# A change to a kernel

A Trainium2 kernel in raw Bass. Each change is traced through the code before it is run; then its result is given, and at the end why.

## The inputs

From the reference program:

~~~python
D_MODEL = 1024
BATCH = 1
SEQ = 512
DEPTH = 1
D_PLE = 256
D_MIX = 2 * D_MODEL
GM_WIDTH = D_MIX // 2
GM_HEADS = 8
GM_HEAD_DIM = GM_WIDTH // GM_HEADS
GM_CHUNK = 128
SSD_WIDTH = D_MIX - GM_WIDTH
SSD_HEAD_DIM = 64
SSD_HEADS = SSD_WIDTH // SSD_HEAD_DIM
SSD_GROUPS = 2
SSD_HEADS_PER_GROUP = SSD_HEADS // SSD_GROUPS
SSD_STATE = 128
SSD_CONV = 4
SSD_CHUNK = 128
D_FF = 4 * D_MODEL
EPS = 1e-6
GM_COLS = 2 * GM_WIDTH
SSD_CONV_CH = SSD_WIDTH + 2 * SSD_GROUPS * SSD_STATE
SSD_COLS = SSD_WIDTH + SSD_CONV_CH + SSD_HEADS
D_IN_PROJ = GM_COLS + SSD_COLS
kernel_name = "hybrid_gmlp_ssd_parallel_heads"
_drawn_inputs = setup_inputs
def setup_inputs(seed: int = 0) -> dict:
    key = jax.random.key(seed)
    ks = jax.random.split(key, 24)
    f32 = jnp.float32
    nrm = lambda k, shape, scale: jax.random.normal(k, shape, f32) * scale
    gain = lambda k, shape: 1.0 + 0.05 * jax.random.normal(k, shape, f32)
    dt_init = jnp.exp(jax.random.uniform(ks[14], (DEPTH, SSD_HEADS), f32,
                                         np.log(1e-3).astype(np.float32), np.log(1e-1).astype(np.float32)))
    return {
        "x": jax.random.normal(ks[0], (BATCH, SEQ, D_MODEL), f32),
        "p": jax.random.normal(ks[1], (DEPTH, BATCH, SEQ, D_PLE), f32),
        "norm_mix_g": gain(ks[2], (DEPTH, D_MODEL)),
        "w_in": nrm(ks[3], (DEPTH, D_MODEL, D_IN_PROJ), D_MODEL ** -0.5),
        "gm_v_norm_g": gain(ks[4], (DEPTH, GM_WIDTH)),
        "gm_ws": nrm(ks[5], (DEPTH, GM_HEADS, GM_CHUNK, GM_CHUNK), GM_CHUNK ** -0.5),
        "gm_bs": gain(ks[6], (DEPTH, GM_HEADS, GM_CHUNK)),
        "gm_out_norm_g": gain(ks[7], (DEPTH, GM_WIDTH)),
        "ssd_conv_w": nrm(ks[8], (DEPTH, SSD_CONV, SSD_CONV_CH), SSD_CONV ** -0.5),
        "ssd_conv_b": nrm(ks[9], (DEPTH, SSD_CONV_CH), 0.02),
        "ssd_dt_bias": dt_init + jnp.log(-jnp.expm1(-dt_init)),
        "ssd_a_log": jnp.log(jax.random.uniform(ks[10], (DEPTH, SSD_HEADS), f32, 1.0, 16.0)),
        "ssd_d": gain(ks[11], (DEPTH, SSD_HEADS)),
        "ssd_norm_g": gain(ks[12], (DEPTH, SSD_WIDTH)),
        "w_out": nrm(ks[13], (DEPTH, D_MIX, D_MODEL), D_MIX ** -0.5),
        "norm_mlp_g": gain(ks[15], (DEPTH, D_MODEL)),
        "w_ff1": nrm(ks[16], (DEPTH, D_MODEL, D_FF), D_MODEL ** -0.5),
        "w_ff2": nrm(ks[17], (DEPTH, D_FF, D_MODEL), D_FF ** -0.5),
        "ple_norm_g": gain(ks[18], (DEPTH, D_MODEL)),
        "w_ple_gate": nrm(ks[19], (DEPTH, D_MODEL, D_MODEL), D_MODEL ** -0.5),
        "w_ple_proj": nrm(ks[20], (DEPTH, D_PLE, D_MODEL), D_PLE ** -0.5),
        "final_norm_g": gain(ks[21], (D_MODEL,)),
    }
def setup_inputs(seed=0):
    import zlib
    import numpy as np
    out = dict(_drawn_inputs(seed))
    spreads = {}
    factors = {'gm_v_norm_g': 4.006, 'ssd_conv_b': 3.87, 'ple_norm_g': 25.791, 'gm_bs': 5.083}
    for name, (base, spread) in spreads.items():
        noise = np.random.default_rng([zlib.crc32(name.encode()), seed]).standard_normal(out[name].shape)
        drawn = base * np.exp(spread * noise) if base else spread * noise
        out[name] = __import__('jax').numpy.asarray(drawn.astype(out[name].dtype))
    for name, factor in factors.items():
        out[name] = (out[name] * factor).astype(out[name].dtype)
    return out
~~~

## The kernel

This version passes the check below. Parts that the changes do not touch are left out, as marked.

~~~python
from contextlib import ExitStack
import concourse.bass as bass
from concourse import mybir
P = 128
F32 = mybir.dt.float32
F32R = mybir.dt.float32r
# ... lines 7 to 13 stand in the diff
TILES = (2, 3, 0, 1)
UNITS = 4
STEPS = 30
FORMS = 11
PRODUCTS = ("B11", "T3", "T2", "T1", "T4", "B21", "B22")
A_FORMS = ("A11", "S3", "S2", "S1", "A22", "A12", "S4")
QUARTER = {"T3": 0, "T1": 0, "B12": 0, "B11": 1, "T2": 1, "T4": 1, "B21": 2, "B22": 3}
SUMS = ("T3", "T2", "T1", "T4")
def build_layer(nc, a, out):
    _, SEQ, D = a["x"].shape
    NS = SEQ // P
    KT = D // P
    W = a["gm_v_norm_g"].shape[1]
# ... lines 27 to 29 left out
    RG = R // G2
# ... lines 31 to 35 left out
    w_in = a["w_in"][0].rearrange("(k p) n -> p k n", p=P)
# ... lines 37 to 40 left out
    w_ple = a["w_ple_proj"][0].rearrange("(k p) n -> p k n", p=P)
    x_dram = a["x"][0].rearrange("(s p) n -> p s n", p=P)
    out_dram = out[0].rearrange("(s p) n -> p s n", p=P)
    p_dram = a["p"][0, 0].rearrange("(s p) n -> p s n", p=P)
    with ExitStack() as ctx:
        def sb(name, shape, dt=F32, where=ctx):
            return where.enter_context(nc.sbuf_tensor(name, shape, dt))
        def sem(name):
            return ctx.enter_context(nc.semaphore(name))
        h = sb("h", [P, NS, D])
        with ExitStack() as early:
            w_raw = sb("w_raw", [P, 4, 2, 512], where=early)
# ... lines 53 to 64 left out
        quarter = [sb(f"quarter{i}", [P, 4, 512]) for i in range(2)]
        ring = {0: form("ring0", 4, 512)}
        ring[2] = form("ring2", 4, 512)
        ring[1] = form("ring1", 4, 512)
# ... lines 69 to 72 left out
        tmp = sb("tmp", [P, 4, 512])
# ... lines 74 to 77 left out
            p_hi = sb("p_hi", [P, 2, SEQ], F32R, where=early)
            p_lo = sb("p_lo", [P, 2, SEQ], F32R, where=early)
# ... lines 80 to 85 left out
            lm = sb("lm", [P, RG, P], where=early)
# ... lines 87 to 100 left out
        ident = sb("ident", [P, P])
        upper = sb("upper", [P, P])
        after = sb("after", [P, P])
        ones = sb("ones", [P, P])
        eps = sb("eps", [P, 1])
        rows = sb("rows", [P, P])
        cols = sb("cols", [P, 68])
# ... lines 108 to 131 left out
        acc = ctx.enter_context(nc.psum_tensor("acc", [P, 4, 512], F32))
        side = ctx.enter_context(nc.psum_tensor("side", [P, 4, 512], F32))
        cs_dram = nc.dram_tensor("cs_dram", [NS * R, P], F32, kind="Internal").ap()
        ple_dram = nc.dram_tensor("ple_dram", [NS, P, D], F32, kind="Internal").ap()
        w_landed = [sem(f"w_landed{i}") for i in range(4)]
        hi_ready = sem("hi_ready")
        lo_ready = sem("lo_ready")
        acc_full = sem("acc_full")
        act_evac = sem("act_evac")
        dve_evac = sem("dve_evac")
        side_full = [sem(f"side_full{i}") for i in range(4)]
        side_free = [sem(f"side_free{i}") for i in range(4)]
# ... lines 144 to 147 left out
        p_landed = sem("p_landed")
# ... lines 149 to 168 left out
        ya_mul, yb_mul = sem("ya_mul"), sem("yb_mul")
# ... lines 170 to 172 left out
        yt_hi, pt_hi = sem("yt_hi"), sem("pt_hi")
        f1_landed = [[sem(f"f1_landed{i}{p}") for p in range(2)] for i in range(3)]
        q_landed = [[sem(f"q_landed{i}{p}") for p in range(2)] for i in range(4)]
        ff_step = sem("ff_step")
        form_hi, form_lo = sem("form_hi"), sem("form_lo")
        t_landed = [[sem(f"t_landed{i}{p}") for p in range(2)] for i in range(2)]
        relu_done, hid_raw = sem("relu_done"), sem("hid_raw")
        s_raw, hid_hi, hid_lo = sem("s_raw"), sem("hid_hi"), sem("hid_lo")
        h_added, h_last = sem("h_added"), sem("h_last")
        ple_stored = [sem(f"ple_stored{i}") for i in range(NS)]
# ... lines 183 to 186 left out
        f_rstd_ready = sem("f_rstd_ready")
# ... lines 188 to 194 stand in the diff
                kind[b] = "pair_act"
            elif X <= b < U:
# ... lines 197 to 199 left out
        before = {b: 4 * sum(kind[c][-3:] == kind[b][-3:] for c in range(b)) for b in kind}
        def emptied(b, s, shift=0):
            return (act_evac if kind[b].endswith("act") else dve_evac), before[b] + s + 1 + shift
        def last_user(b, s):
            pair, prev = kind[b].startswith("pair"), kind[b - 1].startswith("pair") if b else False
            if pair:
                if s >= 2:
# ... lines 207 to 213 stand in the diff
            if t < 17:
                plan.append((("xs", t - 9), (t - 9) % 2))
# ... lines 216 to 227 left out
        for j in range(8):
# ... lines 229 to 232 left out
            if j % 4 < 3:
                plan.append((("state", j), 0))
# ... lines 235 to 241 stand in the diff
        for name, bank in plan:
            fills[name] = (bank, order[bank])
            order[bank] += 1
        def wait_full(eng, name):
            bank, n = fills[name]
            eng.wait_ge(side_full[bank], n + 1)
            return side[:, bank, :]
        def wait_filled(eng, name):
            bank, n = fills[name]
            eng.wait_ge(side_full[bank], n + 1)
        def wait_free(eng, name):
            bank, n = fills[name]
            eng.wait_ge(side_free[bank], n + 1)
# ... lines 255 to 259 left out
        def f1_use(n):
            return sum(m % 3 == n % 3 and m % FORMS < 4 for m in range(n + 1))
        def product_end(u, name):
# ... lines 263 to 268 stand in the diff
        LAST_ADDS = ("B11 above", "B11 right", "T1 right", "T1 left", "C21", "C12")
# ... lines 270 to 274 left out
        def _(sp):
            def piece(b, p, src, dst, shift=0):
                if not (isinstance(b, int) and b == 0):
                    sp.wait_ge(lo_ready, 4 * (b - 1) + p + 1 + shift)
                sp.dma_start(dst, src).then_inc(w_landed[p], 16)
# ... lines 280 to 287 left out
                sp.dma_start(gain[:, slot, :], g.partition_broadcast(P)).then_inc(gain_landed[slot], 16)
# ... lines 289 to 308 stand in the diff
            sp.dma_start(d_skip[:], a["ssd_d"][0].partition_broadcast(P)).then_inc(small_landed, 16)
            sp.wait_ge(dtb_zero, 1)
            sp.dma_start(dt_b[0:R, :], a["ssd_dt_bias"][0].rearrange("(p o) -> p o", o=1)).then_inc(small_landed, 16)
            sp.dma_start(w_dt[:], w_in[:, :, 4 * W + 512:4 * W + 512 + R]).then_inc(small_landed, 16)
# ... lines 313 to 326 left out
            load_rows(OUT + 1, w_out, 4)
            for s in range(NS):
# ... lines 329 to 347 stand in the diff
                                 ).then_inc(f1_landed[n % 3][p], 16)
            def load_quarter(u, name):
                i = QUARTER[name]
                if u:
# ... lines 352 to 360 stand in the diff
                    sp.dma_start(quarter[i][:, 2 * p:2 * p + 2, :], w_ff2[:, k:k + 2, 512 * col:512 * col + 512]
                                 ).then_inc(q_landed[i][p], 16)
            def reload_b12(u):
                for p in range(2):
                    sum_landed(sp, u, "T2", p)
                    sp.wait_ge(form_lo, form_count(u, "T3", p))
# ... lines 367 to 370 left out
# ... lines 371 to 379 stand in the diff
# ... lines 380 to 411 left out
        def _(pool):
# ... lines 413 to 422 left out
# ... lines 423 to 429 stand in the diff
                    pool.wait_ge(v_sum, s - 1)
                pool.tensor_tensor(tmp[:, 2 * (s % 2):2 * (s % 2) + 2, :].rearrange("p a n -> p (a n)"),
# ... lines 432 to 467 left out
            def t_add(u, name, p):
# ... lines 469 to 481 left out
                else:
                    pool.wait_ge(form_lo, form_count(u, "T2", p))
                    pool.wait_ge(q_landed[2][p], 16 * (u + 1))
                    src = quarter[2][at]
# ... lines 486 to 492 left out
        def _(act):
# ... lines 494 to 500 stand in the diff
                elif b >= 2:
                    act.wait_ge(acc_full, 4 * (b - 1))
                n = 1 if b == PLE else 2
                act.activation(w_hi[:, half, 2 * p:2 * p + n, :], w_raw[:, p, 0:n, :], ACT.Copy).then_inc(hi_ready, 1)
            def sums(n, s):
# ... lines 506 to 511 left out
                else:
                    if n == 1:
                        act.wait_ge(*emptied(OUT + 3, s))
                    else:
                        act.wait_ge(h_added, add_count(UNITS - 1, "T4" if s < 2 else "B22"))
# ... lines 517 to 524 stand in the diff
# ... lines 525 to 528 left out
            def xt_evac(n, s):
                hi = a_hi if n == 0 else b_hi
                for q in range(2):
                    bank = wait_full(act, ("xt", n, s, q))
                    if n == 2 and s == 0 and q == 0:
                        act.wait_ge(ff_step, STEPS * (UNITS - 1) + 16)
                    c = s if n < 2 else TILES[s]
                    act.activation(hi[:, 4 * q:4 * q + 4, c * P:c * P + P],
                                   bank.rearrange("p (k n) -> p k n", k=4), ACT.Copy).then_inc(xt_hi, 1)
# ... lines 538 to 547 left out
            def split_form(n, p):
                u, j = divmod(n, FORMS)
                at = (slice(None), slice(2 * p, 2 * p + 2))
                hi, raw, _ = ring[n % 3]
                if j < 4:
                    act.wait_ge(f1_landed[n % 3][p], 16 * f1_use(n))
                    src = raw[at]
                else:
                    name = PRODUCTS[j - 4]
                    src = quarter[QUARTER[name]][at]
                    if name in SUMS:
                        sum_landed(act, u, name, p)
                    else:
                        act.wait_ge(q_landed[QUARTER[name]][p], 16 * (u + 1))
                    act.wait_ge(ff_step, form_end(n - 3))
                act.activation(hi[at], src, ACT.Copy).then_inc(form_hi, 1)
            def relu(u, i):
                n = 8 * u + i
                act.wait_ge(ff_step, STEPS * u + (5 + i if i < 4 else 9 + i))
                if n >= 2:
# ... lines 568 to 574 stand in the diff
                if i == 0 and u:
                    act.wait_ge(s_raw, 7 * u)
                if i == 4 and u:
                    act.wait_ge(ff_step, product_end(u - 1, "B21"))
                dst = a1[:, i, :] if i < 4 else a2[1][:, i - 4, :]
                act.activation(dst, tmp[:, i % 2, :], ACT.Square).then_inc(hid_raw, 1)
            def split_a(u, name):
                if name == "A11":
                    act.wait_ge(hid_raw, 8 * u + 4)
                    act.activation(a11_hi[:], a1[:, :, 0:256], ACT.Copy).then_inc(hid_hi, 1)
                elif name[0] == "A":
                    k = 0 if name == "A2a" else 2
                    act.wait_ge(hid_raw, 8 * u + 8)
# ... lines 588 to 596 stand in the diff
# ... lines 597 to 599 left out
                act.activation(lm[:], seg[:, j % 2], ACT.Exp).then_inc(exp_done, 1)
            def load_seg(j):
# ... lines 602 to 607 left out
                act.dma_start(seg[:, j % 2].rearrange("p r n -> p (r n)"),
                              cs_dram[row:row + RG, :].rearrange("r n -> (r n)").partition_broadcast(P)
# ... lines 610 to 631 stand in the diff
# ... lines 632 to 639 left out
                if 10 <= t < 18:
# ... lines 641 to 646 stand in the diff
# ... lines 647 to 692 left out
                if t == 35:
                    act.wait_ge(m_ssq_ready, 8)
                    act.activation(m_rms[:, 4:8], m_ssq[:, 4:8], ACT.Sqrt, bias=eps[:], scale=2.0 / W
# ... lines 696 to 708 stand in the diff
                        act.wait_ge(silu_done, i - 1)
                    act.activation(conv[:, i % 2, :], acc[:, s, :], ACT.Copy, scale=cols[:, 36 + i:37 + i]
                                   ).then_inc(conv_begun, 1)
                    act.wait_ge(*emptied(b, s))
# ... lines 713 to 716 left out
                    else:
# ... lines 718 to 731 stand in the diff
                act.wait_ge(yb_mul, 4 + i + 1)
# ... lines 733 to 739 left out
# ... lines 740 to 774 stand in the diff
                    for p in range(2):
                        split_form(n + 1, p)
# ... lines 777 to 855 left out
        def _(dve):
            def split_lo(b, p):
                half = b % 2 if b < GATE else 1 - b % 2
                dve.wait_ge(hi_ready, 4 * b + p + 1)
                n = 1 if b == PLE else 2
                dve.tensor_tensor(w_lo[:, half, 2 * p:2 * p + n, :], w_raw[:, p, 0:n, :],
                                  w_hi[:, half, 2 * p:2 * p + n, :].bitcast(F32), ALU.subtract).then_inc(lo_ready, 1)
            def normed(n, s):
                i = 4 * n + s
                dve.wait_ge(rms_ready, i + 1)
                dve.reciprocal(rstd[:, i:i + 1], rms[:, i:i + 1]).then_inc(rstd_ready, 1)
                dve.wait_ge(rstd_ready, i + 1)
                slot, use = ((0, 1), (0, 3), (1, 3))[n]
                c = s if n < 2 else TILES[s]
                if s == 0:
                    dve.wait_ge(gain_landed[slot], 16 * use)
                if n == 0:
                    dst = h[:, s, :]
                else:
                    dst = tmp[:, 2 * (s % 2):2 * (s % 2) + 2, :].rearrange("p a n -> p (a n)")
                dve.scalar_tensor_tensor(dst, h[:, c, :], rstd[:, i:i + 1], gain[:, slot, :], ALU.mult, ALU.mult
                                         ).then_inc(xn_ready, 1)
            def xt_evac(n, s):
                hi, lo = (a_hi, a_lo) if n == 0 else (b_hi, b_lo)
                c = s if n < 2 else TILES[s]
                for q in range(2):
                    name = ("xt", n, s, q)
                    bank = side[:, fills[name][0], :]
                    dve.wait_ge(xt_hi, 8 * n + 2 * s + q + 1)
                    at = (slice(None), slice(4 * q, 4 * q + 4), slice(c * P, c * P + P))
                    dve.tensor_tensor(lo[at], bank.rearrange("p (k n) -> p k n", k=4), hi[at].bitcast(F32),
                                      ALU.subtract).then_inc(side_free[fills[name][0]], 1)
# ... lines 888 to 896 left out
            def add_group(b, s):
                dve.wait_ge(acc_full, 4 * b + s + 1)
# ... lines 899 to 903 left out
# ... lines 904 to 920 stand in the diff
# ... lines 921 to 928 left out
            def mask_cb(j):
# ... lines 930 to 935 left out
# ... lines 936 to 945 stand in the diff
# ... lines 946 to 953 left out
                    freed(dve.tensor_copy(cols[:], bank[:, 0:68]), "cols")
# ... lines 955 to 1028 left out
                                                 ALU.mult, ALU.mult).then_inc(ya_norm, 1)
# ... lines 1030 to 1036 stand in the diff
                        dst = conv[:, i % 2, k:SEQ]
                        ins = dve.scalar_tensor_tensor(dst, acc[:, s, 0:SEQ - k], w, dst, ALU.mult, ALU.add)
# ... lines 1039 to 1062 left out
                    if 9 <= t < 13:
                        hv = h[:, t - 9, :].rearrange("p (g n) -> p g n", g=GH)
# ... lines 1065 to 1071 stand in the diff
                            wait_free(dve, ("mix", head))
                    c0 = 512 * (b - U)
                    hv = h[:, s, c0:c0 + 512]
                    dve.tensor_tensor(hv, hv, tmp[:, s, :], ALU.mult).then_inc(ya_mul, 1)
# ... lines 1076 to 1091 left out
            yt_evac(0, 2, 2)
# ... lines 1093 to 1112 stand in the diff
                    if b == OUT and s % 2:
# ... lines 1114 to 1134 stand in the diff
                else:
# ... lines 1136 to 1172 left out
            def h_finish(what):
                src, hq, op = {
# ... lines 1175 to 1179 left out
                else:
                    dve.wait_ge(ff_step, product_end(UNITS - 1, what[0:3].strip()))
                    dve.wait_ge(h_added, add_count(UNITS - 1, "T3 above" if what[0] == "B" else "T2"))
# ... lines 1183 to 1194 stand in the diff
                    for p in range(2):
                        split_form(n + 1, p)
# ... lines 1197 to 1289 left out
                                      ).then_inc(out_dve, 1)
        @block.tensor
        def _(pe):
            def banks_free(b, s):
                if b:
                    pe.wait_ge(*emptied(*last_user(b, s)))
            def split_ready(b, p):
                pe.wait_ge(lo_ready, 4 * b + p + 1)
            def product(dst, st, mv, start, stop):
                pe.matmul(dst, st[0], mv[0], start=start, stop=False)
                pe.matmul(dst, st[0], mv[1], start=False, stop=False)
                return pe.matmul(dst, st[1], mv[0], start=False, stop=stop)
            def group_rows(b, s, act_hl, between=None):
                banks_free(b, s)
# ... lines 1304 to 1310 stand in the diff
                    at = (slice(None), k, slice(s * P, s * P + P))
                    ins = product(acc[:, s, :], [t[at] for t in act_hl],
                                  [t[:, b % 2, k, :] for t in (w_hi, w_lo)], k == 0, k == KT - 1)
                ins.then_inc(acc_full, 1)
# ... lines 1315 to 1322 left out
            def group_pair(b, s, act_hl, k0, nk=4, between=None):
                banks_free(b, s)
                for n in range(2):
                    if between and n == 1:
                        between()
                    for k in range(nk):
# ... lines 1329 to 1336 stand in the diff
                ins.then_inc(acc_full, 1)
            def open_bank(name):
                bank, n = fills[name]
                if n:
                    pe.wait_ge(side_free[bank], n)
# ... lines 1342 to 1344 left out
            def turn(name, src):
                bank = open_bank(name)
                for i in range(4):
                    ins = pe.transpose(bank[:, i * P:i * P + P], src(i), ident[:])
                filled(ins, name)
            def turn_norm(n, s):
                pe.wait_ge(xn_ready, 4 * n + s + 1)
                if n == 2 and s == 0:
                    pe.wait_ge(h_last, len(LAST_ADDS))
                src = h[:, s, :] if n == 0 else tmp[:, 2 * (s % 2):2 * (s % 2) + 2, :].rearrange("p a n -> p (a n)")
                for q in range(2):
                    turn(("xt", n, s, q), lambda i: src[:, (4 * q + i) * P:(4 * q + i + 1) * P])
            A, B = (a_hi, a_lo), (b_hi, b_lo)
# ... lines 1358 to 1372 stand in the diff
# ... lines 1373 to 1445 left out
                if t >= 34:
                    if t == 34:
                        pe.wait_ge(ya_norm, NS)
                    for k in (2 * (t - 34), 2 * (t - 34) + 1):
# ... lines 1450 to 1456 stand in the diff
                        for q in range(2):
                            wait_free(pe, ("yt", 2 + q, s))
                    def second_half(tiles):
# ... lines 1460 to 1489 stand in the diff
                    elif e == 0 and u:
                        pe.wait_ge(h_added, add_count(u - 1, "B21" if i < 2 else "B22"))
                    elif e == 0:
                        pe.wait_ge(*emptied(PLE, 3 - i // 2))
# ... lines 1494 to 1500 stand in the diff
                n = FORMS * u + 4 + m
                hi, _, lo = ring[n % 3]
# ... lines 1503 to 1518 left out
                for i in range(2):
                    if between and i:
                        between()
                    for k in range(4):
                        if i == 0 and k % 2 == 0:
                            pe.wait_ge(form_lo, 2 * n + k // 2 + 1)
# ... lines 1525 to 1533 stand in the diff
# ... lines 1534 to 1579 left out
~~~

## The check

Each version is built for the chip and then run in the instruction-level simulator with its race detector on. The run must end, and the outputs must be finite and agree with the reference within bounds. A version can fail by a data race, a semaphore race, a deadlock, NaN or inf, wrong values, a read of memory that it has not written, or a refusal by the build. The simulator fills memory that was never written with NaN and refuses most reads of bytes that still belong to an earlier tile.

## Change 1, to the kernel above

~~~diff
--- before.py
+++ after.py
@@ -7,7 +7,8 @@
 ALU = mybir.AluOpType
 ACT = mybir.ActivationFunctionType
 AX = mybir.AxisListType
-V, X, BC, U, Z, OUT, PLE, GATE = 0, 2, 4, 5, 7, 9, 13, 14
+PLE, V, X, BC, U, Z, OUT, GATE = 0, 1, 3, 5, 6, 8, 10, 14
+MIX = 4 * V
 EPS = 1e-6
 WARM = 10
 OUT_DVE = 640
@@ -188,7 +189,7 @@
         out_act, out_dve = sem("out_act"), sem("out_dve")
         out_done = sem("out_done")
         kind = {}
-        for b in range(PLE + 1):
+        for b in range(GATE):
             if b in (OUT, OUT + 1, OUT + 2, OUT + 3):
                 kind[b] = "pair_dve"
             elif b == PLE:
@@ -207,7 +208,8 @@
                     return b, s - 2
                 return b - 1, (s + 2 if prev else 2 * s + 1)
             return b - 1, (2 + s // 2 if prev else s)
-        plan = [(("xt", 0, s, q), (2 * s + q) % 4) for s in range(NS) for q in range(2)]
+        plan = [(("pt", i), i) for i in range(2)]
+        plan += [(("xt", 0, s, q), (2 + 2 * s + q) % 4) for s in range(NS) for q in range(2)]
         plan += [("cols", 2)]
         plan += [(("ws", i), i) for i in range(2)]
         for t in range(9, 20):
@@ -235,7 +237,6 @@
         plan += [(("yt", 0, s), (0, 2, 3, 0)[s]) for s in range(NS)]
         plan += [(("yt", 1, s), (s + 1) % 4) for s in range(NS)]
         plan += [(("yt", 2 + q, s), (2 * s + q) % 4) for s in range(NS) for q in range(2)]
-        plan += [(("pt", k), k) for k in range(2)]
         plan += [(("xt", 1, s, q), (2 * s + q) % 4) for s in range(NS) for q in range(2)]
         plan += [(("xt", 2, j, q), (2 * j + q) % 4) for j in range(NS) for q in range(2)]
         fills, order = {}, [0] * 4
@@ -263,6 +264,8 @@
             return STEPS * u + 16 + 2 * PRODUCTS.index(name) + 2
         def form_count(u, name, p):
             return 2 * (FORMS * u + 4 + PRODUCTS.index(name)) + p + 1
+        def hid_bank(u, i):
+            return (i + (2 if u else 0)) % 4
         def sum_landed(eng, u, name, p):
             eng.wait_ge(t_landed[QUARTER[name]][p], 16 * (2 * u + (1 if name in ("T3", "T2") else 2)))
         ADDS = ("T3 right", "T3 above", "T2", "T4", "B21", "B22")
@@ -289,20 +292,28 @@
             def load_x(s):
                 sp.dma_start(h[:, s, :], x_dram[:, s, :]).then_inc(x_landed[s], 16)
             def first_piece(p):
-                piece(0, p, w_in[:, 2 * p:2 * p + 2, W:W + 512], w_raw[:, p])
+                piece(V, p, w_in[:, 2 * p:2 * p + 2, W:W + 512], w_raw[:, p])
+            sp.dma_start(lm[:].rearrange("p (s k) n -> p s (k n)", s=NS), p_dram).then_inc(p_landed, 16)
+            for p in range(4):
+                piece(PLE, p, w_ple[:, p % 2, 512 * (p // 2):512 * (p // 2) + 512], w_raw[:, p, 0, :])
             load_x(0)
             load_gain(a["norm_mix_g"][0], 0)
-            for p in range(3):
+            for p in range(2):
                 first_piece(p)
             load_x(1)
-            first_piece(3)
+            for p in range(2, 4):
+                first_piece(p)
             load_x(2)
             load_x(3)
+            for s in range(NS):
+                sp.wait_ge(*emptied(PLE, s))
+                sp.dma_start(ple_dram[s], y[:, s, :]).then_inc(ple_stored[s], 16)
             load_k(V + 1, w_in, W + 512)
             cw = a["ssd_conv_w"][0].rearrange("k (i p) -> (k i) p", p=P)
             sp.dma_start(rows[0:48, :], cw).then_inc(rows_landed, 16)
             sp.dma_start(rows[48:60, :], a["ssd_conv_b"][0].rearrange("(i p) -> i p", p=P)).then_inc(rows_landed, 16)
             sp.dma_start(rows[60:68, :], a["gm_bs"][0]).then_inc(rows_landed, 16)
+            sp.wait_ge(ple_stored[0], 16)
             sp.dma_start(y[:, 0:1, :].rearrange("p a (g s) -> p (a g) s", g=GH),
                          a["gm_ws"][0].rearrange("g t s -> t g s")).then_inc(ws_landed, 16)
             sp.dma_start(a_log[:], a["ssd_a_log"][0].partition_broadcast(P)).then_inc(small_landed, 16)
@@ -329,19 +340,15 @@
                 wait_filled(sp, ("yt", 1, s))
                 sp.dma_start(h[:, s, :], x_dram[:, s, :]).then_inc(x_landed[s], 16)
             load_rows(OUT + 2, w_out, 8)
-            sp.wait_ge(yb_mul, 8)
-            sp.dma_start(tmp[:, 0:2, :].rearrange("p a (b n) -> p (a b) n", b=2), p_dram).then_inc(p_landed, 16)
             load_rows(OUT + 3, w_out, 12)
             sp.wait_ge(yb_norm, 8)
-            for p in range(4):
-                piece(PLE, p, w_ple[:, p // 2, 512 * (p % 2):512 * (p % 2) + 512], w_raw[:, p, 0, :])
             def load_f1(n):
                 u, e = divmod(n, FORMS)
                 b, kh = 2 * u + e // 2, e % 2
                 if n >= 3:
                     sp.wait_ge(ff_step, form_end(n - 3))
                 else:
-                    sp.wait_ge(acc_full, 4 * (OUT + 4) if n < 2 else 4 * (PLE + 1))
+                    sp.wait_ge(acc_full, 4 * (OUT + 3) if n < 2 else 4 * (OUT + 4))
                 for p in range(2):
                     k = 4 * kh + 2 * p
                     sp.dma_start(ring[n % 3][1][:, 2 * p:2 * p + 2, :], w_ff1[:, k:k + 2, 512 * b:512 * b + 512]
@@ -352,9 +359,9 @@
                     last = {0: "T1", 1: "T4", 2: "B21", 3: "B22"}[i]
                     sp.wait_ge(form_lo, form_count(u - 1, last, 1))
                 elif i < 2:
-                    sp.wait_ge(lo_ready, 4 * (PLE + 1))
-                else:
-                    sp.wait_ge(acc_full, 4 * (PLE + 1))
+                    sp.wait_ge(lo_ready, 4 * (OUT + 4))
+                else:
+                    sp.wait_ge(acc_full, 4 * (OUT + 4))
                 row, col = int(name[1]) - 1, int(name[2]) - 1
                 for p in range(2):
                     k = 8 * u + 4 * row + 2 * p
@@ -371,9 +378,6 @@
             load_f1(1)
             load_quarter(0, "B12")
             load_quarter(0, "B11")
-            for s in range(NS):
-                sp.wait_ge(*emptied(PLE, s))
-                sp.dma_start(ple_dram[s], y[:, s, :]).then_inc(ple_stored[s], 16)
             load_f1(2)
             load_quarter(0, "B22")
             load_quarter(0, "B21")
@@ -423,7 +427,7 @@
             for t in (wdt_hl, wdt_h):
                 pool.memset(t[:].bitcast(F32), 0.0).then_inc(wdt_zero, 1)
             for s in range(NS):
-                pool.wait_ge(act_evac, 4 + s + 1)
+                pool.wait_ge(act_evac, 4 * (V + 1) + s + 1)
                 if s < 2:
                     pool.wait_ge(xn_ready, 3 + s)
                 else:
@@ -494,7 +498,9 @@
             def split_hi(b, p):
                 half = b % 2 if b < GATE else 1 - b % 2
                 act.wait_ge(w_landed[p], 16 * (b + 1))
-                if b == GATE:
+                if b == V + 1:
+                    act.wait_ge(acc_full, 4 * V)
+                elif b == GATE:
                     act.wait_ge(ff_step, product_end(UNITS - 1, "T4"))
                 elif b > GATE:
                     act.wait_ge(ff_step, STEPS * UNITS)
@@ -517,8 +523,7 @@
                     if s >= 2:
                         wait_filled(act, ("xt", n, s - 2, 1))
                     elif n == 1:
-                        for q in range(2):
-                            wait_filled(act, ("pt", q))
+                        act.wait_ge(yb_mul, 8)
                     else:
                         act.wait_ge(hid_raw, 8 * UNITS)
                 act.activation(junk.rearrange("p a n -> p (a n)"), h[:, s if n < 2 else TILES[s], :], ACT.Square,
@@ -568,7 +573,7 @@
                     act.wait_ge(hid_raw, n - 1)
                 else:
                     wait_filled(act, ("xt", 1, 2 + i, 1))
-                act.activation(tmp[:, i % 2, :], acc[:, (i + 2) % 4, :], ACT.Relu).then_inc(relu_done, 1)
+                act.activation(tmp[:, i % 2, :], acc[:, hid_bank(u, i), :], ACT.Relu).then_inc(relu_done, 1)
             def square(u, i):
                 n = 8 * u + i
                 act.wait_ge(relu_done, n + 1)
@@ -588,9 +593,6 @@
                     act.activation(a2[0][:, k:k + 2, :], a2[1][:, k:k + 2, :], ACT.Copy).then_inc(hid_hi, 1)
                 else:
                     act.wait_ge(s_raw, 7 * u + {"S3": 1, "S1": 5, "S2": 6, "S4": 7}[name])
-                    if u == 0 and name in ("S1", "S2"):
-                        for s in range(NS):
-                            act.wait_ge(ple_stored[s], 16)
                     hi, raw, _ = s_form[int(name[1])]
                     act.activation(hi[:], raw[:], ACT.Copy).then_inc(hid_hi, 1)
             def exp_seg(j):
@@ -610,22 +612,31 @@
                               ).then_inc(seg_landed[j % 2], 16)
             act.wait_ge(eps_ready, 1)
             act.activation(early_rms[:], eps[:], ACT.Sqrt).then_inc(sqrt_loaded, 1)
+            for i in range(2):
+                act.activation(p_hi[:, i, :], wait_full(act, ("pt", i)), ACT.Copy).then_inc(pt_hi, 1)
+            for p in range(4):
+                split_hi(PLE, p)
             sums(0, 0)
-            split_hi(0, 0)
-            xt_evac(0, 0)
-            split_hi(0, 1)
-            split_hi(0, 2)
-            sums(0, 1)
-            split_hi(0, 3)
-            xt_evac(0, 1)
-            sums(0, 2)
-            sums(0, 3)
+            for s in range(4):
+                if s == 1:
+                    sums(0, 1)
+                if s == 2:
+                    xt_evac(0, 0)
+                    sums(0, 2)
+                if s == 3:
+                    xt_evac(0, 1)
+                    sums(0, 3)
+                split_hi(V, s)
+                act.wait_ge(acc_full, 4 * PLE + s + 1)
+                i = 2 * (s % 2)
+                act.activation(y[:, s, :].rearrange("p (a n) -> p a n", a=2), acc[:, i:i + 2, :],
+                               ACT.Copy).then_inc(act_evac, 1)
             seg_at = {18: 0, 19: 1}
             seg_at.update({17 + 2 * j: j for j in range(2, 8)})
-            for t in range(4 * OUT):
-                b, s = divmod(t, 4)
-                if 1 <= t < 3:
-                    xt_evac(0, t + 1)
+            for t in range(4 * (OUT - V)):
+                b, s = V + t // 4, t % 4
+                if t < 2:
+                    xt_evac(0, t + 2)
                 if t >= 22 and t % 2 == 0:
                     exp_seg((t - 20) // 2)
                 if t == 17:
@@ -641,6 +652,8 @@
                     bank = wait_full(act, ("xs", t - 10))
                     if t == 10:
                         wait_free(act, ("ws", 1))
+                        for s_ in range(1, NS):
+                            act.wait_ge(ple_stored[s_], 16)
                     ins = act.activation(y[:, :, (t - 10) * P:(t - 10) * P + P],
                                          bank.rearrange("p (c n) -> p c n", c=NS), ACT.Copy)
                     freed(ins, ("xs", t - 10))
@@ -696,13 +709,13 @@
                                    ).then_inc(m_rms_ready, 1)
                 if t == 19:
                     exp_seg(0)
-                act.wait_ge(acc_full, t + 1)
+                act.wait_ge(acc_full, 4 * b + s + 1)
                 if b < X:
                     if t < 4:
                         wait_filled(act, ("xt", 0, s, 1))
-                    act.activation(h[:, s, 512 * b:512 * b + 512], acc[:, s, :], ACT.Gelu).then_inc(act_evac, 1)
+                    act.activation(h[:, s, 512 * (b - V):512 * (b - V) + 512], acc[:, s, :], ACT.Gelu).then_inc(act_evac, 1)
                 elif b < U:
-                    i = t - 4 * X
+                    i = 4 * (b - X) + s
                     if i == 0:
                         wait_free(act, "cols")
                     if i >= 2:
@@ -718,14 +731,14 @@
                         dst = bcT[:, i - 8, :]
                     act.activation(dst, conv[:, i % 2, :], ACT.Silu, bias=cols[:, 48 + i:49 + i]).then_inc(silu_done, 1)
                 elif b < Z:
-                    i = t - 4 * U
+                    i = 4 * (b - U) + s
                     if i < 4:
                         act.wait_ge(v_sum, NS)
                     else:
                         act.wait_ge(ya_mul, i - 3)
                     act.activation(tmp[:, s, :], acc[:, s, :], ACT.Gelu).then_inc(act_evac, 1)
                 else:
-                    i = t - 4 * Z
+                    i = 4 * (b - Z) + s
                     act.wait_ge(ya_mul, 5 + i) if i < 4 else act.wait_ge(yb_mul, i - 3)
                     act.activation(tmp[:, s, :], acc[:, s, :], ACT.Silu).then_inc(act_evac, 1)
             for i in range(4):
@@ -740,35 +753,22 @@
             yt_evac(0, 3)
             for b in range(OUT, OUT + 4):
                 for s in range(4):
-                    split_hi(b + 1, s)
-                    t = 4 * b + s
+                    if b < OUT + 3:
+                        split_hi(b + 1, s)
+                    t = 4 * b + s - MIX
                     if b == OUT and s < 2:
                         for i in (2 * s, 2 * s + 1):
                             yt_evac(1, i)
                     if 41 <= t < 45:
                         for q in range(2):
                             yt_evac(2 + q, t - 41)
-                    if t == 45:
-                        for k in range(2):
-                            bank = wait_full(act, ("pt", k))
-                            act.activation(p_hi[:, k, :], bank, ACT.Copy).then_inc(pt_hi, 1)
                     if b == OUT + 3:
                         if s >= 2:
                             xt_evac(1, s - 2)
                         sums(1, s)
-            for s in range(4):
-                if s == 0:
-                    xt_evac(1, 2)
-                if s == 2:
-                    xt_evac(1, 3)
-                act.wait_ge(acc_full, 4 * PLE + s + 1)
-                if s == 0:
-                    for i in range(NS):
-                        wait_filled(act, ("yt", 3, i))
-                i = 2 * (s % 2)
-                act.activation(y[:, s, :].rearrange("p (a n) -> p a n", a=2), acc[:, i:i + 2, :],
-                               ACT.Copy).then_inc(act_evac, 1)
-                split_form(s // 2, s % 2)
+                        split_form(s // 2, s % 2)
+            xt_evac(1, 2)
+            xt_evac(1, 3)
             for u in range(UNITS):
                 n = FORMS * u
                 if u:
@@ -904,17 +904,32 @@
                 i = 2 * (s % 2)
                 hs = h[:, s, :].rearrange("p (a n) -> p a n", a=2)
                 dve.tensor_tensor(hs, hs, acc[:, i:i + 2, :], ALU.add).then_inc(dve_evac, 1)
+            def split_form(n, p):
+                j = n % FORMS
+                at = (slice(None), slice(2 * p, 2 * p + 2))
+                hi, raw, lo = ring[n % 3]
+                src = raw[at] if j < 4 else quarter[QUARTER[PRODUCTS[j - 4]]][at]
+                dve.wait_ge(form_hi, 2 * n + p + 1)
+                dve.tensor_tensor(lo[at], src, hi[at].bitcast(F32), ALU.subtract).then_inc(form_lo, 1)
             dve.memset(eps[:], EPS).then_inc(eps_ready, 1)
+            for i in range(2):
+                dve.wait_ge(pt_hi, i + 1)
+                name = ("pt", i)
+                dve.tensor_tensor(p_lo[:, i, :], side[:, fills[name][0], :], p_hi[:, i, :].bitcast(F32),
+                                  ALU.subtract).then_inc(side_free[fills[name][0]], 1)
+            for p in range(4):
+                split_lo(PLE, p)
             normed(0, 0)
-            split_lo(0, 0)
-            xt_evac(0, 0)
-            split_lo(0, 1)
-            split_lo(0, 2)
-            normed(0, 1)
-            split_lo(0, 3)
-            xt_evac(0, 1)
-            normed(0, 2)
-            normed(0, 3)
+            for s in range(4):
+                if s == 1:
+                    normed(0, 1)
+                if s == 2:
+                    xt_evac(0, 0)
+                    normed(0, 2)
+                if s == 3:
+                    xt_evac(0, 1)
+                    normed(0, 3)
+                split_lo(V, s)
             step = [0]
             def chain(ins):
                 step[0] += 1
@@ -936,10 +951,10 @@
                 dve.wait_ge(exp_done, j + 1)
                 dve.tensor_tensor(lm[:], lm[:], cbm[:, None, :].broadcast_to([P, RG, P]), ALU.mult
                                   ).then_inc(lm_ready, 1)
-            for t in range(4 * OUT):
-                b, s = divmod(t, 4)
-                if 1 <= t < 3:
-                    xt_evac(0, t + 1)
+            for t in range(4 * (OUT - V)):
+                b, s = V + t // 4, t % 4
+                if t < 2:
+                    xt_evac(0, t + 2)
                 if t == 16:
                     bank = wait_full(dve, "decay")
                     dve.tensor_copy(cs[:], bank[:, 0:NS * R]).then_inc(cs_ready, 1)
@@ -1030,7 +1045,7 @@
                 if t == 19:
                     mask_cb(0)
                 if X <= b < U:
-                    i = t - 4 * X
+                    i = 4 * (b - X) + s
                     dve.wait_ge(conv_begun, i + 1)
                     for k in range(1, 4):
                         w = cols[:, 12 * (3 - k) + i:12 * (3 - k) + i + 1]
@@ -1065,7 +1080,7 @@
                         dve.tensor_tensor(hv, hv, v_rstd[:, t - 9, :][:, :, None].broadcast_to([P, GH, P]),
                                           ALU.mult).then_inc(v_scaled, 1)
                 elif U <= b < Z:
-                    i = t - 4 * U
+                    i = 4 * (b - U) + s
                     dve.wait_ge(*emptied(b, s))
                     if i == 0 or i == 4:
                         for head in range(4 * (i // 4), 4 * (i // 4) + 4):
@@ -1093,20 +1108,15 @@
             yt_evac(0, 3, 3)
             for b in range(OUT, OUT + 4):
                 for s in range(4):
-                    t = 4 * b + s
-                    split_lo(b + 1, s)
+                    t = 4 * b + s - MIX
+                    if b < OUT + 3:
+                        split_lo(b + 1, s)
                     if b == OUT and s < 2:
                         for i in (2 * s, 2 * s + 1):
                             yt_evac(1, i, 4 + i)
                     if 41 <= t < 45:
                         for q in range(2):
                             yt_evac(2 + q, t - 41, 8 + 2 * (t - 41) + q)
-                    if t == 45:
-                        for k in range(2):
-                            dve.wait_ge(pt_hi, k + 1)
-                            name = ("pt", k)
-                            dve.tensor_tensor(p_lo[:, k, :], side[:, fills[name][0], :], p_hi[:, k, :].bitcast(F32),
-                                              ALU.subtract).then_inc(side_free[fills[name][0]], 1)
                     if b == OUT + 3 and s >= 2:
                         xt_evac(1, s - 2)
                     add_group(b, s)
@@ -1114,21 +1124,12 @@
                         yb_scale(s // 2)
                     if b == OUT + 3:
                         normed(1, s)
-            def split_form(n, p):
-                j = n % FORMS
-                at = (slice(None), slice(2 * p, 2 * p + 2))
-                hi, raw, lo = ring[n % 3]
-                src = raw[at] if j < 4 else quarter[QUARTER[PRODUCTS[j - 4]]][at]
-                dve.wait_ge(form_hi, 2 * n + p + 1)
-                dve.tensor_tensor(lo[at], src, hi[at].bitcast(F32), ALU.subtract).then_inc(form_lo, 1)
+                        split_form(s // 2, s % 2)
             def s_add(u, name, k0=0, k1=4):
                 k = slice(k0, k1)
                 a11, a21 = a1[:, k, 0:256], a1[:, k, 256:512]
                 a12, a22 = a2[1][:, k, 0:256], a2[1][:, k, 256:512]
                 s1, s2, s3, s4 = [s_form[i][1][:, k, :] for i in (1, 2, 3, 4)]
-                if u == 0 and name in ("S1", "S2"):
-                    for s in range(NS):
-                        dve.wait_ge(ple_stored[s], 16)
                 if name == "S3":
                     dve.wait_ge(hid_raw, 8 * u + 4)
                     ins = dve.tensor_tensor(s3, a21, a11, ALU.subtract)
@@ -1183,12 +1184,8 @@
                 if LAST_ADDS.index(what):
                     dve.wait_ge(h_last, LAST_ADDS.index(what))
                 dve.tensor_tensor(hq, hq, src, op).then_inc(h_last, 1)
-            for s in range(4):
-                if s == 0:
-                    xt_evac(1, 2)
-                if s == 2:
-                    xt_evac(1, 3)
-                split_form(s // 2, s % 2)
+            xt_evac(1, 2)
+            xt_evac(1, 3)
             for u in range(UNITS):
                 n = FORMS * u
                 if u:
@@ -1304,7 +1301,7 @@
                 for k in range(KT):
                     if between and k == KT - 2:
                         between()
-                    if b == 0 and k % 4 == 0:
+                    if b == V and k % 4 == 0:
                         wait_free(pe, ("xt", 0, s, k // 4))
                     if s == 0 and k % 2 == 0:
                         split_ready(b, k // 2)
@@ -1329,8 +1326,8 @@
                         if s == 0 and n == 0 and nk == 4:
                             split_ready(b, k)
                         elif s == 0 and nk == 2:
-                            split_ready(b, 2 * k + n)
-                        sub = 2 * k + n if nk == 4 else 2 * (2 * k + n)
+                            split_ready(b, 2 * n + k)
+                        sub = 2 * k + n if nk == 4 else 2 * (2 * n + k)
                         at = (slice(None), k0 + k, slice(s * P, s * P + P))
                         ins = product(acc[:, 2 * (s % 2) + n, :], [t[at] for t in act_hl],
                                       [t[:, b % 2, sub, :] for t in (w_hi, w_lo)], k == 0, k == nk - 1)
@@ -1358,15 +1355,21 @@
             pe.wait_ge(consts_ready, 3)
             for i in range(WARM):
                 pe.matmul(acc[:, i % 2, 0:P], ident[:], ones[:], start=True, stop=True)
-            turn_norm(0, 0)
-            for i in range(WARM):
-                pe.matmul(acc[:, i % 2, 0:P], ident[:], ones[:], start=True, stop=True)
-            for t in range(4 * OUT):
-                b, s = divmod(t, 4)
+            pe.wait_ge(p_landed, 16)
+            for q in range(2):
+                turn(("pt", q), lambda i: lm[:, 2 * i + q, :])
+            for q in range(2):
+                wait_free(pe, ("pt", q))
+            for s in range(4):
+                group_pair(PLE, s, (p_hi, p_lo), 0, nk=2)
+                if s:
+                    turn_norm(0, s - 1) if s < 3 else None
+            for t in range(4 * (OUT - V)):
+                b, s = V + t // 4, t % 4
                 if X <= b < U:
                     group_cols(b, s, A)
                 else:
-                    group_rows(b, s, A, (lambda: turn_norm(0, t + 1)) if t < NS - 1 else None)
+                    group_rows(b, s, A, (lambda: turn_norm(0, t + 2)) if t < NS - 2 else None)
                 if t == 2:
                     pe.wait_ge(rows_landed, 16 * 3)
                     filled(pe.transpose(open_bank("cols")[:, 0:68], rows[0:68, :], ident[0:68, 0:68]), "cols")
@@ -1450,7 +1453,7 @@
                         turn(("yt", 0, k), lambda i: h[:, k, i * P:i * P + P])
             for b in range(OUT, OUT + 4):
                 for s in range(4):
-                    t = 4 * b + s
+                    t = 4 * b + s - MIX
                     if b < OUT + 2:
                         wait_free(pe, ("yt", b - OUT, s))
                     elif b == OUT + 2:
@@ -1460,30 +1463,22 @@
                         for i in tiles:
                             turn(("yt", 1, i), lambda k: h[:, i, (4 + k) * P:(5 + k) * P])
                     group_pair(b, s, A if b < OUT + 2 else B, 4 * ((b - OUT) % 2),
-                               between=(lambda: second_half((0, 1))) if t == 4 * OUT else None)
-                    if t == 4 * OUT:
+                               between=(lambda: second_half((0, 1))) if b == OUT and s == 0 else None)
+                    if b == OUT and s == 0:
                         second_half((2, 3))
                     if 40 <= t < 44:
                         i = t - 40
                         pe.wait_ge(yb_norm, 5 + i)
                         for q in range(2):
                             turn(("yt", 2 + q, i), lambda k: y[:, i, (4 * q + k) * P:(4 * q + k + 1) * P])
-                    if t == 44:
-                        pe.wait_ge(p_landed, 16)
-                        for q in range(2):
-                            turn(("pt", q), lambda i: tmp[:, i // 2, 256 * (i % 2) + q * P:256 * (i % 2) + (q + 1) * P])
                     if b == OUT + 3 and s:
                         turn_norm(1, s - 1)
-            for k in range(2):
-                wait_free(pe, ("pt", k))
-            for s in range(4):
-                group_pair(PLE, s, (p_hi, p_lo), 0, nk=2)
-                if s == 1:
-                    turn_norm(1, 3)
             def product_f1(u, e):
                 n = FORMS * u + e
                 hi, _, lo = ring[n % 3]
                 kh = e % 2
+                if n < 2:
+                    return
                 for i in range(4):
                     if e == 2:
                         pe.wait_ge(relu_done, 8 * u + i + 1)
@@ -1494,7 +1489,7 @@
                     for k in range(4):
                         if i == 0 and k % 2 == 0:
                             pe.wait_ge(form_lo, 2 * n + k // 2 + 1)
-                        ins = product(acc[:, (i + 2) % 4, :], [t[:, k, i * P:i * P + P] for t in (hi, lo)],
+                        ins = product(acc[:, hid_bank(u, i), :], [t[:, k, i * P:i * P + P] for t in (hi, lo)],
                                       [t[:, 4 * kh + k, :] for t in B], kh == 0 and k == 0, kh == 1 and k == 3)
                     ins.then_inc(ff_step, 1)
             def product_f2(u, m, between=None):
@@ -1525,9 +1520,26 @@
                         ins = product(bank[:, i, :], [t[:, k, c0 + i * P:c0 + i * P + P] for t in left],
                                       [t[:, k, :] for t in (hi, lo)], opens and k == 0, ends and k == 3)
                     ins.then_inc(ff_step, 1)
-            for s in range(NS):
-                for q in range(2):
-                    wait_free(pe, ("xt", 1, s, q))
+            def first_block(half):
+                cols = slice(256 * half, 256 * half + 256)
+                for s in (2 * half, 2 * half + 1):
+                    for q in range(2):
+                        wait_free(pe, ("xt", 1, s, q))
+                for kh in range(2):
+                    hi, _, lo = ring[kh]
+                    for i in range(4):
+                        if half == 0 and kh == 0:
+                            pe.wait_ge(*emptied(OUT + 3, 2 + i // 2))
+                        for k in range(4):
+                            if half == 0 and i == 0 and k % 2 == 0:
+                                pe.wait_ge(form_lo, 2 * kh + k // 2 + 1)
+                            ins = product(acc[:, i, cols], [t[:, k, i * P:i * P + P] for t in (hi, lo)],
+                                          [t[:, 4 * kh + k, cols] for t in B], kh == 0 and k == 0, kh == 1 and k == 3)
+                        if half:
+                            ins.then_inc(ff_step, 1)
+            first_block(0)
+            turn_norm(1, 3)
+            first_block(1)
             for u in range(UNITS):
                 for e in range(4):
                     product_f1(u, e)
~~~

### Trace

1. Hunks in order.
- Constants: PLE becomes 0, V 1, X 3, BC 5, U 6, Z 8, OUT 10, GATE 14; `MIX = 4 * V`.
- `kind` covers `range(GATE)`; the plan puts `("pt", i)` first, on side banks 0 and 1, with `xt 0` shifted by 2.
- `hid_bank` is new.
- SP loads p into `lm`, then the PLE weights, and stores `ple_dram` from `y` early; the gm_ws load waits on `ple_stored[0]`.
- Ring and quarter load waits move to OUT+3 and OUT+4.
- Pool's act_evac base, ACT's `split_hi`, `sums` and `relu`, and the ple_stored waits change.
- ACT and DVE get a PLE prologue; their t loops start at V; `split_form` moves into OUT+3.
- PE: the PLE sub index is reordered, PLE runs first, and `first_block` computes unit 0's first hidden block in two column halves.

2. Block numbering and weights. Does each semaphore target still match its count? `split_hi` waits `w_landed[p]` at `16 * (b + 1)`. PLE is the first piece (16) and V the second (32), and `piece` skips its wait only for b = 0. Pieces use `w_ple[:, p % 2, 512 * (p // 2)...]`, so k = p%2 and n = p//2. The matmul reads sub `2 * (2 * n + k)`, which is 2p, the slot the split writes, after `split_ready(b, 2 * n + k)`. These agree. PLE uses half 0, V half 1, and V+1 (half 0) waits `acc_full` 4, which is all of PLE.

3. The p path. `lm` has R/2 = 8 rows of 128, so 4 x 256 values fit. PE waits `p_landed` 16 and transposes `lm[:, 2 * i + q, :]`, which is row block i, half q. ACT waits for the fill and writes `p_hi`; DVE waits `pt_hi`, writes `p_lo` and frees the bank. PE waits on both frees before the first PLE matmul. What else shares the addresses of `p_hi` and `lm` is in left-out lines, so nothing is claimed there.

4. Accumulator banks in the PLE prologue. `group_pair` writes `acc[:, 2 * (s % 2) + n, :]`: s=0 takes banks 0,1; s=1 banks 2,3; s=2 banks 0,1 again; s=3 banks 2,3 again. ACT evacuates with `acc[:, i:i + 2, :]`, i = 2(s%2), into `y[:, s]`, then increments `act_evac`. What holds s=2 behind ACT's evacuation of s=0? `last_user(0, 2)` would return (0, 0), hence act_evac 1. The caller, however, is:
`if b:` / `pe.wait_ge(*emptied(*last_user(b, s)))`
With b = PLE = 0 the wait is never issued. Before the change block 0 was V, whose four groups had one bank each, so the guard lost nothing; PLE was block 13 and did wait.

5. Could another wait order it? The PE instructions before the s=2 group are: group s=0, group s=1, then `turn_norm(0, 0)`. `split_ready` is taken at s == 0 only. `turn_norm(0, 0)` waits `xn_ready` 1, from DVE's `normed(0, 0)`, which waits `rms_ready` 1. ACT issues `sums(0, 0)` before its loop, ahead of `split_hi(V, 0)` and of evacuation 0. That chain proves nothing about evacuation 0. The transposes open `("xt", 0, 0, q)` on side banks 2 and 3 as first fills, so `if n:` skips their wait. PE can therefore start s=2 into banks 0 and 1 with act_evac still 0.

6. The s=3 group follows `turn_norm(0, 1)`, which waits `xn_ready` 2. That goes back to `sums(0, 1)`, issued on ACT after evacuation 0 but before evacuation 1. Its side banks 0 and 1 wait `side_free` 1, which is only the pt evacuation. So s=3 into banks 2,3 is likewise unordered with ACT's read of s=1. Two pairs of accesses are open. The Trainium skill's page on PSUM says the hardware neither arbitrates nor stalls between a TensorE write and a ScalarE read of one bank and quadrant, so an ordering must come from a semaphore, and none does.

7. V after PLE: b = 1 takes the guard. `last_user(1, s)` has prev pair, giving (0, 2 + s//2): banks 0,1 wait for evacuation 2, banks 2,3 for evacuation 3. That is right.

8. Store and reuse of `y`: SP waits `emptied(PLE, s)` before each store; gm_ws into `y[:, 0]` waits `ple_stored[0]`, and ACT at t = 10 waits for stores 1 to 3 before writing all four slots. That closes the removed ple_stored waits at S1 and S2.

9. `first_block`. Banks i = 0,1 wait `emptied(OUT+3, 2)` and 2,3 wait `emptied(OUT+3, 3)`, the right last users. Half 1's start flag clears the whole bank's written bits, but half 0's groups in those columns have finished and the data stays. Increments in half 1 only give 8 steps; relu i < 4 waits 5+i, which follows both halves. `hid_bank(0, i)` equals i for writer and reader, and e = 2 waits `relu_done`.

10. Could the OUT+3 loop lock up? ACT's `split_form(0, 0)` needs `f1_landed`, whose load waits `acc_full` 4*(OUT+3), groups that PE issues before it. DVE does `normed(1, s)` ahead of its `split_form`, so PE's `turn_norm` is fed. No cycle shows.

11. Weighing: the missing wait in steps 4 to 6 is met first, in the opening block, and on every schedule those accesses are unordered. Corrupted PLE values could follow from it, but the race detector should report the conflict itself. The forecast is a data race on `acc` between PE's PLE s=2 group and ACT's evacuation of s=0.

Verdict before the run: it fails with a data race (chance of passing: 4 in 100).

### Result

The version failed with a data race.

~~~text
PsumBankConflict: PSUM bank conflict (core 0): PE WRITE(acc) and the earlier Activation READ(acc) both use PSUM bank 0, partitions 0-31, and nothing orders them: the earlier instruction is Activation instruction #11 and engine PE is only synchronized with Activation instructions through #9.
Prior Instruction I-592 : ACT Activation wait:S[acc_full]>=1 out=[dt.float32@y_set:[[4096, 128], [1, 1024]]] in=[dt.float32@acc_set:[[2048, 128], [1, 1024]], 0, 1, 0] func=ActivationFunctionType.Copy  update:S[act_evac]++1
Current Instruction I-2922 :  PE Matmult out=[dt.float32@acc_set:[[2048, 128], [1, 512]]] in=[dt.float32r@w_hi_set:[[8192, 128], [1, 512]], dt.float32r@p_hi_set+256:[[1024, 128], [1, 128]]] start_tensor_calc=True stop_tensor_calc=False tile_size=(128, 128) tile_position=(0, 0) 
~~~

## Trying a fix

Step 4 found it: I-2922 is the PLE group s=2 writing bank 0, Activation #11 is the evacuation of s=0, and `if b:` skips the `act_evac` wait because PLE is 0. Step 6's s=3 pair needs the same cure. Groups 0 and 1 need no wait.

~~~diff
--- before.py
+++ after.py
@@ -1289,5 +1289,5 @@
         def _(pe):
             def banks_free(b, s):
-                if b:
+                if b or s >= 2:
                     pe.wait_ge(*emptied(*last_user(b, s)))
             def split_ready(b, p):
~~~

Groups s=2 and s=3 of PLE now wait for `act_evac` 1 and 2, which `last_user` and `emptied` already yield. ACT reaches both evacuations on work that PE issues earlier, so no cycle forms. Later blocks keep their waits. The remaining risk is a second fault: `p_hi` or `lm` may likely share bytes with other early tensors, and the left-out lines may hold old counts. Passing is still the likelier result. Chance of passing: 77 in 100.

The patched version passed the check.

The run confirms that `if b or s >= 2:` removes the reported conflict and brings in no deadlock; the patched version was not run on a chip. It cures the fault: s=2 and s=3 wait on the evacuations that last read their banks, so only the unsafe overlap is given up and the whole change stays. The forecast's remark on `p_hi` and `lm` is a guess at left-out lines, marked as likely there.

## Why change 1 failed

A guard that exempts block 0 from waiting is sound only while no group of block 0 writes a bank that another engine may still be reading for an earlier group, or while another wait orders the two. V met that as block 0, with one bank per s, and PLE, as block 13, took the wait.

A chip would be exposed too: the Trainium skill's PSUM page says a TensorE write and a ScalarE read of one bank and quadrant are not arbitrated, and an early overwrite would also spoil the copied sums (not run).

The trace in hindsight. The forecast before the change's run was right. Steps 4 and 5 decided it: the first found the skipped wait, the second ruled out the `xn_ready` chain as a substitute. Step 6's second pair, s=3 against evacuation 1 on banks 2 and 3, is not named by the message; the patched version closes it through the same line. Step 3 left open who shares the bytes of `p_hi` and `lm`, and step 8 relied on unprinted users of `y`; the patched version raised no complaint there in the simulator, which settles nothing about the chip.

To carry over. When blocks are renumbered or reordered, check each guard that exempts block 0: the exemption is safe only if the new first block does not reuse its own PSUM banks, or if some other wait orders each reuse after the last access by another engine.
